# A change to a kernel

A Trainium2 kernel in Tile for eight cores. Each change is traced through the code before it is run; then its result is given, and at the end why.

## The reference

~~~python
import math
import jax, jax.numpy as jnp
from jax import lax
import numpy as np
D_MODEL = 1024
BATCH = 1
SEQ = 256
DEPTH = 2
N_MIXERS = 4
MIXER_WIDTH = D_MODEL // N_MIXERS
D_MIX = N_MIXERS * MIXER_WIDTH
GROUPS_PER_MIXER = 4
GROUP_DIM = MIXER_WIDTH // GROUPS_PER_MIXER
D_IN_PROJ = 8 * MIXER_WIDTH
SCONV_K = 3
SGU_CHUNK = 128
CCONV_K = 31
POOL_WINDOWS = (2, 4, 8, 16)
N_XATTN_HEADS = 4
XATTN_HEAD_DIM = D_MODEL // N_XATTN_HEADS
N_MEM = 256
D_FF = 2816
EPS = 1e-6
kernel_name = "hybrid_parallel_group_macaron_decoder"
def rmsnorm(x, g):
    xf = x.astype(jnp.float32)
    y = xf * lax.rsqrt(jnp.mean(xf * xf, axis=-1, keepdims=True) + EPS)
    return (y * g.astype(jnp.float32)).astype(x.dtype)
def layernorm(x, g, b=None):
    xf = x.astype(jnp.float32)
    mu = jnp.mean(xf, axis=-1, keepdims=True)
    var = jnp.mean(jnp.square(xf - mu), axis=-1, keepdims=True)
    y = (xf - mu) * lax.rsqrt(var + EPS) * g.astype(jnp.float32)
    if b is not None:
        y = y + b.astype(jnp.float32)
    return y.astype(x.dtype)
def swiglu_ffn(h, w_in, w_out):
    g, u = jnp.split(h @ w_in, 2, axis=-1)
    return (jax.nn.silu(g) * u) @ w_out
def causal_depthwise_conv(x, w):
    k = w.shape[0]
    return lax.conv_general_dilated(
        x, w[:, None, :].astype(x.dtype), window_strides=(1,), padding=((k - 1, 0),),
        dimension_numbers=("NWC", "WIO", "NWC"), feature_group_count=x.shape[-1])
def mixer_short_conv(bg, cg, xt, conv_w):
    return bg * causal_depthwise_conv(cg * xt, conv_w)
def mixer_spatial_gating(u, v, norm_g, w_s, b_s):
    bsz, s, _ = v.shape
    vn = layernorm(v, norm_g)
    vr = vn.reshape(bsz, s // SGU_CHUNK, SGU_CHUNK, GROUPS_PER_MIXER, GROUP_DIM)
    w_causal = jnp.tril(w_s)
    mixed = jnp.einsum("hts,bcshd->bcthd", w_causal.astype(vr.dtype), vr)
    mixed = mixed + b_s.T[None, None, :, :, None].astype(vr.dtype)
    return u * mixed.reshape(bsz, s, MIXER_WIDTH)
def mixer_conformer_conv(a, g, conv_w, ln_g, ln_b):
    y = a * jax.nn.sigmoid(g)
    y = causal_depthwise_conv(y, conv_w)
    y = layernorm(y, ln_g, ln_b)
    return jax.nn.silu(y)
def mixer_multiscale_pool(w, pool_w, pool_scale):
    bsz, s, _ = w.shape
    wf = w.astype(jnp.float32)
    cs = jnp.cumsum(wf, axis=1)
    pos = jnp.arange(s, dtype=jnp.int32)
    outs = []
    for gi, k in enumerate(POOL_WINDOWS):
        sl = slice(gi * GROUP_DIM, (gi + 1) * GROUP_DIM)
        csg = cs[:, :, sl]
        shifted = jnp.pad(csg, ((0, 0), (k, 0), (0, 0)))[:, :s]
        count = jnp.minimum(pos + 1, k).astype(jnp.float32)[None, :, None]
        outs.append((csg - shifted) / count - wf[:, :, sl])
    pooled = jnp.stack(outs, axis=2).astype(w.dtype)
    y = jnp.einsum("bsgc,gcd->bsgd", pooled, pool_w)
    return y.reshape(bsz, s, MIXER_WIDTH) * pool_scale
def cross_attention(h, m, wq, wkv, wo):
    bsz, s, _ = h.shape
    q = (h @ wq).reshape(bsz, s, N_XATTN_HEADS, XATTN_HEAD_DIM)
    k, v = jnp.split(m @ wkv, 2, axis=-1)
    k = k.reshape(bsz, N_MEM, N_XATTN_HEADS, XATTN_HEAD_DIM)
    v = v.reshape(bsz, N_MEM, N_XATTN_HEADS, XATTN_HEAD_DIM)
    scores = jnp.einsum("bshd,bmhd->bhsm", q, k).astype(jnp.float32) / math.sqrt(XATTN_HEAD_DIM)
    p = jax.nn.softmax(scores, axis=-1).astype(v.dtype)
    o = jnp.einsum("bhsm,bmhd->bshd", p, v).reshape(bsz, s, D_MODEL)
    return o @ wo
def setup_float32(seed: int = 0) -> dict:
    key = jax.random.key(0)
    ks = iter(jax.random.split(key, 32))
    L, D, W = DEPTH, D_MODEL, MIXER_WIDTH
    def nrm(shape, fan_in):
        return jax.random.normal(next(ks), shape, jnp.float32) * (fan_in ** -0.5)
    def gain(shape):
        return 1.0 + 0.02 * jax.random.normal(next(ks), shape, jnp.float32)
    def small(shape):
        return 0.02 * jax.random.normal(next(ks), shape, jnp.float32)
    return {
        "x": jax.random.normal(next(ks), (BATCH, SEQ, D), jnp.float32),
        "mem": jax.random.normal(next(ks), (BATCH, N_MEM, D), jnp.float32),
        "norm_ffn1": gain((L, D)),
        "ffn1_w_in": nrm((L, D, 2 * D_FF), D),
        "ffn1_w_out": nrm((L, D_FF, D), D_FF),
        "norm_mix": gain((L, D)),
        "mix_w_in": nrm((L, D, D_IN_PROJ), D),
        "sconv_w": nrm((L, SCONV_K, W), SCONV_K),
        "sgu_norm_g": gain((L, W)),
        "sgu_w": nrm((L, GROUPS_PER_MIXER, SGU_CHUNK, SGU_CHUNK), SGU_CHUNK),
        "sgu_b": gain((L, GROUPS_PER_MIXER, SGU_CHUNK)),
        "cconv_w": nrm((L, CCONV_K, W), CCONV_K),
        "cconv_ln_g": gain((L, W)),
        "cconv_ln_b": small((L, W)),
        "pool_w": nrm((L, len(POOL_WINDOWS), GROUP_DIM, GROUP_DIM), GROUP_DIM),
        "pool_scale": gain((L, W)),
        "mix_w_out": nrm((L, D_MIX, D), D_MIX),
        "norm_xattn": gain((L, D)),
        "norm_mem": gain((L, D)),
        "xattn_wq": nrm((L, D, D), D),
        "xattn_wkv": nrm((L, D, 2 * D), D),
        "xattn_wo": nrm((L, D, D), D),
        "norm_ffn2": gain((L, D)),
        "ffn2_w_in": nrm((L, D, 2 * D_FF), D),
        "ffn2_w_out": nrm((L, D_FF, D), D_FF),
        "norm_final": gain((D,)),
    }
def reference_float32(x, mem, norm_ffn1, ffn1_w_in, ffn1_w_out, norm_mix, mix_w_in, sconv_w,
              sgu_norm_g, sgu_w, sgu_b, cconv_w, cconv_ln_g, cconv_ln_b, pool_w, pool_scale,
              mix_w_out, norm_xattn, norm_mem, xattn_wq, xattn_wkv, xattn_wo,
              norm_ffn2, ffn2_w_in, ffn2_w_out, norm_final):
    W = MIXER_WIDTH
    split_points = [W, 2 * W, 3 * W, 4 * W, 5 * W, 6 * W, 7 * W]
    for l in range(DEPTH):
        x = x + 0.5 * swiglu_ffn(rmsnorm(x, norm_ffn1[l]), ffn1_w_in[l], ffn1_w_out[l])
        h = rmsnorm(x, norm_mix[l])
        z = h @ mix_w_in[l]
        a_b, a_c, a_x, b_u, b_v, c_a, c_g, d_w = jnp.split(z, split_points, axis=-1)
        y_a = mixer_short_conv(a_b, a_c, a_x, sconv_w[l])
        y_b = mixer_spatial_gating(b_u, b_v, sgu_norm_g[l], sgu_w[l], sgu_b[l])
        y_c = mixer_conformer_conv(c_a, c_g, cconv_w[l], cconv_ln_g[l], cconv_ln_b[l])
        y_d = mixer_multiscale_pool(d_w, pool_w[l], pool_scale[l])
        y = jnp.concatenate([y_a, y_b, y_c, y_d], axis=-1)
        x = x + y @ mix_w_out[l]
        x = x + cross_attention(rmsnorm(x, norm_xattn[l]), rmsnorm(mem, norm_mem[l]),
                                xattn_wq[l], xattn_wkv[l], xattn_wo[l])
        x = x + 0.5 * swiglu_ffn(rmsnorm(x, norm_ffn2[l]), ffn2_w_in[l], ffn2_w_out[l])
    return rmsnorm(x, norm_final)
_drawn_inputs = setup_float32
def setup_float32(seed=0):
    import zlib
    import numpy as np
    out = dict(_drawn_inputs(seed))
    spreads = {}
    factors = {'norm_ffn1': 4.308,
     'sgu_norm_g': 8.0,
     'sgu_b': 5.839,
     'cconv_ln_g': 8.0,
     'cconv_ln_b': 8.0,
     'pool_scale': 6.34,
     'norm_xattn': 8.0,
     'norm_mem': 8.0,
     'norm_ffn2': 6.785,
     'norm_final': 2.798}
    for name, (base, spread) in spreads.items():
        noise = np.random.default_rng([zlib.crc32(name.encode()), seed]).standard_normal(out[name].shape)
        drawn = base * np.exp(spread * noise) if base else spread * noise
        out[name] = __import__('jax').numpy.asarray(drawn.astype(out[name].dtype))
    for name, factor in factors.items():
        out[name] = (out[name] * factor).astype(out[name].dtype)
    return out
def setup_inputs():
    return {k: jnp.asarray(v).astype(jnp.bfloat16) for k, v in setup_float32(0).items()}
def reference(**inputs):
    out = reference_float32(**{k: v.astype(jnp.float32) for k, v in inputs.items()})
    return jax.tree.map(lambda v: v.astype(jnp.bfloat16), out)
~~~

## The kernel

This version passes the check below. Parts that the changes do not touch are left out, as marked.

~~~python
import ml_dtypes
import numpy as np
import concourse.bass as bass
from concourse import mybir
ALL = ("core_a", "core_b", "hbm")
PAIR = ("core_a", "core_b")
BF = mybir.dt.bfloat16
HF = mybir.dt.float16
F32 = mybir.dt.float32
AF = mybir.ActivationFunctionType
OP = mybir.AluOpType
AX = mybir.AxisListType
GROUPS = [list(range(8))]
EPS = 1e-6
L = 2
def input_shard_spec():
    return {
        "ffn1_w_out": (None, ALL, None),
        "ffn2_w_out": (None, ALL, None),
        "norm_mix": (None, ALL),
        "norm_xattn": (None, ALL),
        "norm_ffn2": (None, ALL),
# ... lines 23 to 34 left out
def _bands():
    b = np.zeros((8, 128, 3, 128), np.float32)
    s, t = np.arange(128)[:, None], np.arange(128)[None, :]
    for c in range(8):
        k = (2, 4, 8, 16)[c // 2]
        inside = ((t - s >= 0) & (t - s < k)).astype(np.float32)
        b[c, :, 0] = inside / np.minimum(t + 1, k) - (s == t)
        b[c, :, 1] = inside / k - (s == t)
        b[c, :, 2] = (t - s + 128 < k) / k
    return b
def _free(ap):
    n = 1
    for d in ap.shape[1:]:
        n *= d
    return n
class _Clock:
    def __init__(self):
        self.free, self.ready, self.read, self.war, self.bank = {}, {}, {}, {}, {}
        self.uses, self.room = {}, {"b": 4, "s": 3}
    def at(self, a, eng=None):
        parts = self.ready.get(a.tensor.name)
        if not parts:
            return 0.0
        hit = parts.get(a.offset)
        if hit is not None and hit[2] == tuple(a.shape):
            parts = {0: hit}
        return max(t + (0.0 if eng is None else 0.17 if e != eng else 0.06) for t, e, _ in parts.values())
    def put(self, a, t, eng):
        self.ready.setdefault(a.tensor.name, {})[a.offset] = (t, eng, tuple(a.shape))
    def run(self, eng, cost, outs, ins):
        t = max(
            [self.free.get(eng, 0.0)]
            + [self.at(a, eng) for a in ins]
            + [self.war.get(a.tensor.name, 0.0) for a in outs]
        )
# ... lines 70 to 83 left out
    def move(self, dst, src, size, issue):
        if src:
            q, t = "X", max(self.at(a) for a in src) + 0.55
            t += 0.4 if self.free.get("D", 0.0) > t else 0.0
        else:
            q, t = ("D" if size > 65536 else "C"), issue
            t += 0.6 if q == "C" and size > 8192 and self.free.get("D", 0.0) > t else 0.0
        t = max(t, self.free.get(q, 0.0)) + size / 345e3
        self.free[q] = t
        for a in dst:
            self.put(a, t + (0.4 if src else 1.4), "D")
    def when(self, aps):
        return max([0.0] + [self.at(a) for a in aps])
    def cost(self, eng, op, outs, ins, kw):
        n = _free(outs[0])
# ... lines 99 to 116 left out
                def emit(*args, **kw):
                    r = call(*args, **kw)
                    named = [kw[k] for k in ("out", "accum_out") if k in kw]
                    outs = named or [args[0]]
                    rest = list(args if named else args[1:]) + [v for k, v in kw.items() if k not in ("out", "accum_out")]
                    ins = [a for a in rest if hasattr(a, "tensor")]
                    if op == "dma_start":
                        clock.free[eng] = clock.free.get(eng, 0.0) + 0.55
                        clock.move(outs, [], min(65536, outs[0].shape[0] * 2 * _free(outs[0])), clock.free[eng])
                    else:
                        clock.run(eng, clock.cost(eng, op, outs, ins, kw), outs, ins)
                    return r
                return emit
        return Tap()
def _merge(clock, streams, busy):
    live = [[t0, i, g, None, 0, "P", ""] for i, (t0, g) in enumerate(streams)]
    done = {}
    while live:
# ... lines 135 to 151 left out
        if v[0] == "bulk":
            s[4] = v[1]
        elif v[0] == "set":
            done[v[1]] = s[0]
        elif v[0] == "wait":
            s[3] = v[1]
        elif v[0] == "at":
            s[0] = max(s[0], v[1])
        else:
            s[5], s[6] = v[0][0], v[0][1:]
            s[0] = max(s[0], clock.when(v[1:]) + 0.15) if len(v) > 1 else s[0]
def kernel(tc, ins, outs):
    nc = tc.nc
    out = outs[0]
    pid = nc.partition_id()
    eye = np.eye(128, dtype=np.float32)
    c_id = nc.inline_tensor(eye.astype(ml_dtypes.bfloat16), name="c_id")
    c_idh = nc.inline_tensor(eye.astype(np.float16), name="c_idh")
    c_f32 = nc.inline_tensor(
        np.concatenate([eye, np.tile(np.eye(32, dtype=np.float32), (4, 1)), np.tril(np.ones((128, 128), np.float32))], axis=1),
        name="c_f32",
    )
    c_band = nc.inline_tensor(_bands(), name="c_band")
    E = mybir.EngineType
    with (
        tc.sbuf_pool(name="wp", bufs=1) as wp,
        tc.sbuf_pool(name="cp", bufs=1) as cp,
        tc.sbuf_pool(name="ap", bufs=2) as ap,
        tc.psum_pool(name="pb", bufs=4) as pb,
        tc.psum_pool(name="psm", bufs=3) as psm,
        tc.psum_pool(name="pw", bufs=1) as pwarm,
        tc.manual_schedule(engines={E.PE, E.Activation, E.DVE}),
    ):
        clock = _Clock()
        slots = {"big": [], "sm": []}
        def psum(pool, shape, dt, name, uses):
            t = pool.tile(shape, dt, name=name + "_", tag=name)
            n = t[:].tensor.name
            k = 4 if name == "big" else 3
            if len(slots[name]) >= k:
                clock.war[n] = clock.read.get(slots[name][-k], 0.0) + 0.1
            slots[name].append(n)
            clock.uses[n] = uses
            clock.room[name[0]] -= uses > 0
            return t
        def big(shape, dt=F32, uses=1):
            return psum(pb, shape, dt, "big", uses)
        def sm(shape, dt=F32, uses=1):
            return psum(psm, shape, dt, "sm", uses)
        V, S, G, T = (clock.tap(e, o) for e, o in (("V", nc.vector), ("A", nc.scalar), ("G", nc.gpsimd), ("P", nc.tensor)))
        pace = []
        def wload(dst, src, depth=3):
            i = nc.sync.dma_start(out=dst, in_=src)
            if len(pace) >= depth:
                tc.add_manual_dep(
                    i.ins,
                    pace[-depth].ins.name,
                    mybir.DependencyInfo(mybir.DependencyClass.Sync, mybir.DependencyReason.DATA),
                    reason="pace",
                )
            pace.append(i)
            clock.free["SP"] = max(clock.free.get("SP", 0.6), clock.free.get("D", 0.0) - 0.8 * depth) + 0.45
            clock.move([dst], [], dst.shape[0] * 2 * _free(dst), clock.free["SP"])
        def cload(shape, src, dt=BF, name=None, eng=None):
            t = cp.tile(shape, dt, name=name)
            (eng or nc.gpsimd).dma_start(out=t[:], in_=src)
            return t
        w1i, w1o = {}, {}
        wzraw = {}
        def load_zraw(l, depth=2):
            t = wp.tile([128, 2048], BF, name=f"wzraw{l}", tag="wzraw")
            wload(t[:, 0:1024], ins["mix_w_in"][l][:, 0:1024], depth)
            wload(t[:, 1024:2048], ins["mix_w_in"][l][:, 1024:2048], depth)
            wzraw[l] = t
        def load_ffn(key, l, nm, step=4, depth=3):
            t = wp.tile([128, 8, 2, 352], BF, name=f"wi_{key}", tag="wi", bufs=3)
            src = ins[nm + "_w_in"][l].rearrange("(k p) n -> p k n", p=128)
            for k in range(0, 8, step):
                for j in range(2):
                    wload(t[:, k : k + step, j, :], src[:, k : k + step, bass.ds(pid * 352 + 2816 * j, 352)], depth)
            w1i[key] = t
            if key == (0, 0):
                load_zraw(0, depth)
            o = wp.tile([128, 3, 1024], BF, name=f"wo_{key}", tag="wof", bufs=3)
            so = ins[nm + "_w_out"][l]
            for t3 in range(2):
                wload(o[:, t3, :], so[128 * t3 : 128 * t3 + 128, :], depth)
            wload(o[:96, 2, :], so[256:352, :], depth)
            w1o[key] = o
        def gload(dst, src):
            G.dma_start(out=dst, in_=src)
        xn = cp.tile([128, 2, 1024], BF, name="xn")
        nat1 = cp.tile([8, 128], BF, name="nat1")
        ident = cp.tile([128, 128], BF, name="ident")
        identh = cp.tile([128, 128], HF, name="identh")
        wload(xn[:, 0, :], ins["x"][0, 0:128, :])
        wload(ident[:], c_id[:])
        wload(nat1[:], ins["norm_ffn1"][0].rearrange("(k p) -> k p", p=128))
        wload(xn[:, 1, :], ins["x"][0, 128:256, :])
        onesb = cp.tile([128, 128], BF, name="onesb")
        V.memset(onesb[:], 1.0)
        neghalf = cp.tile([128, 2], F32, name="neghalf")
        V.memset(neghalf[:], -0.5)
        S.copy(neghalf[:], neghalf[:])
        S.dma_start(out=identh[:], in_=c_idh[:])
        load_ffn((0, 0), 0, "ffn1", step=2, depth=14)
        onesf = cp.tile([128, 128], F32, name="onesf")
        G.memset(onesf[:], 1.0)
        mean1k = cp.tile([128, 1], BF, name="mean1k")
        G.memset(mean1k[:], 1.0 / 1024)
        epsc = cp.tile([128, 1], F32, name="epsc")
        G.memset(epsc[:], EPS)
        natg = cp.tile([24, 128], BF, name="natg")
        G.memset(natg[:], 0.0)
        xown = cp.tile([128, 2, 128], BF, name="xown")
        praw = cp.tile([128, 2, 2, 128], BF, name="praw")
        G.memset(praw[:], 0.0)
        psc = cp.tile([128, 2, 256], BF, name="psc")
        pwall = cp.tile([128, 2, 256], HF, name="pwall")
        pw = {l: pwall[:, l, :].rearrange("p (g f) -> p g f", g=2) for l in range(L)}
        cf32 = cp.tile([128, 288], F32, name="cf32")
        identf, mask4, tril = cf32[:, 0:128], cf32[:, 128:160], cf32[:, 160:288]
        gf = cp.tile([128, 24], F32, name="gf")
        gh2 = cp.tile([128, 8], F32, name="gh2")
        gmix, gx, g2, g1own, gmem = gf[:, 0:2], gf[:, 2:4], gf[:, 4:6], gf[:, 6:7], gf[:, 8:24]
        natc = cp.tile([74, 32], BF, name="natc")
        G.memset(natc[:], 0.0)
        wcf = cp.tile([128, 2, 8], F32, name="wcf")
        G.memset(wcf[:], 0.0)
        cvf = cp.tile([32, 10], F32, name="cvf")
        wAs = {l: cvf[:, 3 * l : 3 * l + 3] for l in range(L)}
        lnhg = {l: cvf[:, 6 + l : 7 + l] for l in range(L)}
        lnhb = {l: cvf[:, 8 + l : 9 + l] for l in range(L)}
        swall = cp.tile([128, 2, 128], BF, name="swall")
        sgu1 = cp.tile([128, 2, 32], BF, name="sgu1")
        sgug = {l: sgu1[:, l, :] for l in range(L)}
        sgb1 = cp.tile([1, 2, 128], BF, name="sgb1")
        sgb = {l: sgb1[:, l, :] for l in range(L)}
        band = cp.tile([128, 3, 128], F32, name="band")
        gfin = cp.tile([128, 128], BF, name="gfin")
        def consts_a():
            for i, nm in enumerate(("norm_mix", "norm_xattn", "norm_ffn2")):
                gload(natg[2 * i : 2 * i + 2, :], ins[nm][:, :])
            gload(natg[6:7, :], ins["norm_ffn1"][1:2, bass.ds(pid * 128, 128)])
            gload(natg[8:24, :], ins["norm_mem"][:, :].rearrange("l (k p) -> (l k) p", p=128))
            gload(xown[:], ins["x"][0].rearrange("(h p) f -> p h f", p=128)[:, :, bass.ds(pid * 128, 128)])
            for g in range(4):
                o = 64 * (g % 2)
                gload(praw[o : o + 64, :, g // 2, o : o + 64], ins["pool_w"][:, g].rearrange("l c d -> c l d"))
            gload(psc[:], ins["pool_scale"][:, :].rearrange("(a l) f -> a l f", a=1).to_broadcast([128, 2, 256]))
        def consts_b():
            gload(cf32[:], c_f32[:])
            gload(natc[0:62, :], ins["cconv_w"][:, :, :].rearrange("l k c -> (l k) c"))
            gload(natc[64:70, :], ins["sconv_w"][:, :, :].rearrange("l k c -> (l k) c"))
            gload(natc[70:72, :], ins["cconv_ln_g"][:, :])
            gload(natc[72:74, :], ins["cconv_ln_b"][:, :])
            gload(swall[:], ins["sgu_w"][:, 0].rearrange("l t s -> t l s"))
            gload(sgu1[:], ins["sgu_norm_g"][:, :].rearrange("(a l) c -> a l c", a=1).to_broadcast([128, 2, 32]))
            gload(sgb1[:], ins["sgu_b"][:, 0, :].rearrange("(a l) t -> a l t", a=1))
            gload(band[:], c_band[bass.ds(pid, 1), :, :, :].rearrange("a p m c -> (a p) m c"))
        def gains():
            p = sm([128, 24], BF)
            T.transpose(p[:], natg[:], ident[0:24, 0:24])
            yield "V", p[:]
            V.tensor_copy(gf[:], p[:])
            V.tensor_scalar(out=gh2[:], in0=gf[:, 0:8], scalar1=0.5, scalar2=None, op0=OP.mult)
            yield "Ps", gf[:], natc[:]
        def taps():
            p = sm([32, 74], BF, 6)
            T.transpose(p[:], natc[:], ident[0:74, 0:74])
            yield "V", p[:]
            pv = p[:, 0:62].rearrange("c (l k) -> c l k", l=2)
            for i in range(4):
                if i:
                    src, dst = pv[:, :, i - 1 : i + 28 : 4], wcf[32 * i : 32 * i + 32, :, 0:8]
                else:
                    src, dst = pv[:, :, 3:28:4], wcf[0:32, :, 1:8]
                V.tensor_scalar(out=dst, in0=src, scalar1=0.5, scalar2=None, op0=OP.mult)
            V.tensor_copy(cvf[:, 0:6], p[:, 64:70])
            V.tensor_scalar(out=cvf[:, 6:10], in0=p[:, 70:74], scalar1=0.5, scalar2=None, op0=OP.mult)
            yield "V", wcf[:], cvf[:]
        sguT, DC, DA = {}, {}, {}
        wz, wy, wq, wk, wv, wo = {}, {}, {}, {}, {}, {}
        Y4, A2 = {}, {}
        for l in range(L):
            Y4[l] = cp.tile([128, 31 + 256], HF, name=f"Y4{l}")
            A2[l] = cp.tile([32, 2 + 256], HF, name=f"A2{l}")
            G.memset(Y4[l][:, 0:31], 0.0)
            G.memset(A2[l][:, 0:2], 0.0)
        def prep_mix(l):
            DC[l] = cp.tile([128, 8, 32], BF, name=f"DC{l}")
            for m in range(8):
                V.tensor_scalar(out=DC[l][:, m, :], in0=mask4, scalar1=wcf[:, l, m : m + 1], scalar2=None, op0=OP.mult)
                if m % 2:
                    yield ("V",)
            DA[l] = cp.tile([32, 3, 32], BF, name=f"DA{l}")
            for m in range(3):
                V.tensor_scalar(out=DA[l][:, m, :], in0=mask4[0:32], scalar1=wAs[l][:, m : m + 1], scalar2=None, op0=OP.mult)
            G.tensor_mul(swall[:, l, :], swall[:, l, :], tril)
            yield "Ps", swall[:]
            p = sm([128, 128], BF)
            T.transpose(p[:], swall[:, l, :], ident[:])
            yield "A", p[:]
            sguT[l] = cp.tile([128, 128], BF, name=f"sguT{l}")
            S.copy(sguT[l][:], p[:])
        def prep_wz(l):
            zs = ap.tile([128, 8, 8, 32], HF, name="zs", tag="zsmg", bufs=1)
            raw = wzraw[l]
            yield "V", raw[:]
            for m, blk in ((0, 1), (1, 5), (2, 3), (3, 2), (4, 6), (5, 0), (7, 4)):
                src = raw[:, 256 * blk : 256 * blk + 256].rearrange("p (s n) -> p s n", s=8)
                V.tensor_copy(zs[:, :, m, :], src)
                yield ("V",)
            if l == 0:
                yield "V", praw[:], psc[:]
                V.tensor_mul(pwall[:], praw[:].rearrange("p l g f -> p l (g f)"), psc[:])
            yield "Ps", raw[:]
            for gp in range(2):
                p = sm([128, 128], BF)
                T.transpose(p[:], raw[:, 1792 + 128 * gp : 1920 + 128 * gp], ident[:])
                yield "A", p[:]
                wdT = ap.tile([128, 128], HF, name="wdT")
                S.copy(wdT[:], p[:])
                yield "Ps", wdT[:], pwall[:]
                q = sm([128, 128])
                T.matmul(q[:], lhsT=wdT[:], rhs=pw[l][:, gp, :], start=True, stop=True)
                yield "V", q[:]
                V.tensor_copy(zs[:, 4 * gp : 4 * gp + 4, 6, :], q[:].rearrange("p (s n) -> p s n", s=4))
                yield "Ps", zs[:]
            wz[l] = wp.tile([128, 8, 256], HF, name=f"wz{l}")
            with tc.collective(replica_groups=GROUPS, shared_outs=[wz[l][:]], sems=1, stream="w") as cc:
                (recv,) = cc.sems
                inc = cc.remote_dma_broadcast_einops(
                    wz[l][:], zs[:].rearrange("p s m n -> p s (m n)"), remote_sem=recv, rearrange="R p S f -> S p R f"
                )
                cc.wait_inc(recv, inc, acquire=[wz[l][:]])
            clock.move([wz[l][:]], [zs[:]], 2 << 18, 0.0)
            yield "Ps", wz[l][:]
            yield ("set", ("wz", l))
        def load_wy(l):
            wy[l] = wp.tile([128, 8, 128], BF, name=f"wy{l}")
            src = ins["mix_w_out"][l].rearrange("(m r n) f -> m n r f", m=4, r=8)
            for m in range(4):
                wload(wy[l][32 * m : 32 * m + 32, :, :], src[m], 4)
        def load_kv(l):
            wk[l] = wp.tile([128, 8, 256], BF, name=f"wk{l}", tag="wk")
            wv[l] = wp.tile([128, 8, 128], BF, name=f"wv{l}", tag="wv")
            skv = ins["xattn_wkv"][l].rearrange("(k p) n -> p k n", p=128)
            hd = (pid // 2) * 256
            for k in (0, 4):
                wload(wk[l][:, k : k + 4, :], skv[:, k : k + 4, bass.ds(hd, 256)], 2)
            for k in (0, 4):
                wload(wv[l][:, k : k + 4, :], skv[:, k : k + 4, bass.ds(pid * 128 + 1024, 128)], 2)
        def load_attn(l):
            wq[l] = wp.tile([128, 8, 256], BF, name=f"wq{l}")
            wo[l] = wp.tile([128, 8, 128], BF, name=f"wo{l}")
            sq = ins["xattn_wq"][l].rearrange("(k p) n -> p k n", p=128)
            hd = (pid // 2) * 256
            for k in (0, 4):
                wload(wq[l][:, k : k + 4, :], sq[:, k : k + 4, bass.ds(hd, 256)], 2)
            so = ins["xattn_wo"][l].rearrange("(k p) n -> p k n", p=128)
            for k in (0, 4):
                wload(wo[l][:, k : k + 4, :], so[:, k : k + 4, :], 2)
        rst, xg, xs, xsg = {}, {}, {}, {}
        def rstd_of(ms, h, name):
            r = ap.tile([128, 1], F32, name=f"rst{name}{h}", bufs=2)
            G.tensor_tensor(out=r[:], in0=ms, in1=neghalf[:, 0:1], op=OP.pow)
            return r
        g1all = cp.tile([128, 8], F32, name="g1all")
        idle = pwarm.tile([128, 128], F32, name="idle")
        def busy(n):
            for _ in range(n):
                T.matmul(idle[:], lhsT=onesb[:], rhs=onesb[:], start=True, stop=True)
        def warm():
            busy(26)
            p = sm([128, 8], BF)
            T.transpose(p[:], nat1[:], ident[0:8, 0:8])
            V.tensor_copy(g1all[:], p[:])
        def start(h):
            ps_ = [(sm if q > 1 else big)([128, 2, 128], BF, 4) for q in range(4)]
            for k in range(8):
                T.transpose(ps_[k // 2][:, k % 2, :], xn[:, h, 128 * k : 128 * k + 128], ident[:])
            yield "A", ps_[0][:]
            xh = ap.tile([128, 8, 128], HF, name=f"xg{h}", bufs=2)
            xl = ap.tile([128, 8, 128], HF, name=f"xl{h}", bufs=1)
            xg[h] = [xh, xl]
            for k in range(8):
                S.activation(out=xh[:, k, :], in_=ps_[k // 2][:, k % 2, :], func=AF.Copy, scale=g1all[:, k : k + 1])
            first_rstd(h)
            for k in range(8):
                V.scalar_tensor_tensor(
                    out=xl[:, k, :], in0=ps_[k // 2][:, k % 2, :], scalar=g1all[:, k : k + 1], in1=xh[:, k, :], op0=OP.mult, op1=OP.subtract
                )
            yield "P", xh[:]
        def first_rstd(h):
            junk = ap.tile([128, 1024], BF, name="junk", bufs=1)
            ssq = ap.tile([128, 1], F32, name="ssq0")
            S.activation(out=junk[:], in_=xn[:, h, :], func=AF.Square, scale=1.0 / 32, accum_out=ssq[:])
            G.tensor_tensor(out=ssq[:], in0=ssq[:], in1=epsc[:], op=OP.add)
            rst[h] = rstd_of(ssq[:], h, "x")
        def own(h):
            p2 = sm([128, 128], BF)
            T.transpose(p2[:], xown[:, h, :], ident[:])
            yield "V", p2[:]
            xs[h] = ap.tile([128, 128], F32, name=f"xs{h}", bufs=2)
            V.tensor_copy(xs[h][:], p2[:])
            xsg[h] = ap.tile([128, 128], F32, name=f"xsg{h}", bufs=2)
            V.tensor_scalar(out=xsg[h][:], in0=xs[h][:], scalar1=gmix[:, 0:1], scalar2=None, op0=OP.mult)
        def update_and_gather(h, psum, mult, gcol, gm, gnext, P=1):
            snd = ap.tile([128, 128], HF, name=f"snd{h}", bufs=1)
            V.scalar_tensor_tensor(out=snd[:], in0=psum, scalar=gm, in1=xsg[h][:], op0=OP.mult, op1=OP.add)
            xnew = ap.tile([128, 128], F32, name=f"xs{h}", bufs=2)
            V.scalar_tensor_tensor(out=xnew[:], in0=psum, scalar=mult, in1=xs[h][:], op0=OP.mult, op1=OP.add)
            if P == 2:
                snl = ap.tile([128, 128], HF, name=f"snl{h}", bufs=1)
                V.scalar_tensor_tensor(out=snl[:], in0=xnew[:], scalar=gcol, in1=snd[:], op0=OP.mult, op1=OP.subtract)
            sq = ap.tile([128, 128], BF, name=f"sq{h}")
            S.activation(out=sq[:], in_=xnew[:], func=AF.Square)
            xs[h] = xnew
            xgn = [ap.tile([128, 8, 128], HF, name=f"xg{h}", bufs=2)]
            if P == 2:
                xgn.append(ap.tile([128, 8, 128], HF, name=f"xl{h}", bufs=1))
            sqr = ap.tile([128, 8, 1], F32, name=f"sqr{h}", bufs=2)
            sqs = ap.tile([128, 1], F32, name=f"sqs{h}")
            yield "Ps", sq[:]
            pq = sm([128, 1])
            T.matmul(pq[:], lhsT=sq[:], rhs=mean1k[:], start=True, stop=True)
# ... lines 479 to 490 left out
            if gnext is not None:
                xsg[h] = ap.tile([128, 128], F32, name=f"xsg{h}", bufs=2)
# ... lines 493 to 496 left out
        def get_rstd(h):
            tot = ap.tile([128, 1], F32, name=f"tot{h}")
            V.tensor_reduce(out=tot[:], in_=sqr_of[h][:].rearrange("p r a -> p (r a)"), axis=AX.X, op=OP.add)
            rst[h] = rstd_of(tot[:], h, "x")
        sqr_of = {}
        def gather(h, src, name):
            dst = ap.tile([128, 8, 128], HF, name=f"{name}{h}", tag=f"ex{h}", bufs=2)
            with tc.collective(replica_groups=GROUPS, shared_outs=[dst[:]], sems=1, stream=h) as cc:
                (recv,) = cc.sems
                inc = cc.remote_dma_broadcast_einops(dst[:], src, remote_sem=recv, repeat="R p f -> S p R f")
                cc.wait_inc(recv, inc, acquire=[dst[:]])
            clock.move([dst[:]], [src], 1 << 18, 0.0)
            return dst
        CH = ((0, 128), (128, 128), (256, 96))
        def ffn(h, key, res):
            wi, w2 = w1i[key], w1o[key]
            x = xg[h]
            P = len(x)
            rh = ap.tile([128, 2], F32, name=f"rh{h}")
            th = ap.tile([128, 352], F32, name=f"th{h}")
            a = ap.tile([128, 352], F32, name=f"a{h}", bufs=1)
            hb = ap.tile([128, 352], HF, name=f"hb{h}")
            hT = ap.tile([128, 3, 128], HF, name=f"hT{h}")
            Q = 2 if key == (0, 0) else 1
            part = [ap.tile([128, 8, 128], HF, name=f"part{h}_{q}", tag=f"part{h}" if q == 0 else f"snx{h}", bufs=1) for q in range(Q)]
            po = {}
            def scales():
                r = rst[h]
                V.tensor_scalar(out=rh[:, 0:1], in0=r[:], scalar1=0.5, scalar2=None, op0=OP.mult)
                V.tensor_scalar(out=rh[:, 1:2], in0=rh[:, 0:1], scalar1=r[:], scalar2=None, op0=OP.mult)
            def act(t):
                o, n = CH[t]
                S.activation(out=th[:, o : o + n], in_=gu[t][:, 0, :], func=AF.Tanh, scale=rh[:, 0:1])
            def mul(t):
                o, n = CH[t]
                V.scalar_tensor_tensor(out=a[:, o : o + n], in0=th[:, o : o + n], scalar=1.0, in1=gu[t][:, 0, :], op0=OP.add, op1=OP.mult)
                V.scalar_tensor_tensor(out=hb[:, o : o + n], in0=gu[t][:, 1, :], scalar=rh[:, 1:2], in1=a[:, o : o + n], op0=OP.mult, op1=OP.mult)
            def flip(t):
                o, n = CH[t]
                pt = sm([128, 128], HF)
                T.transpose(pt[:n, :], hb[:, o : o + n], identh[:])
                S.copy(hT[:n, t, :], pt[:n, :])
            def outp(t, q):
                n = CH[t][1]
                if t == 0 and q == 0:
                    for i in range(2):
                        po[i] = big([128, 4, 128], uses=Q)
                T.matmul(
                    po[q][:].rearrange("p a b -> p (a b)"),
                    lhsT=hT[:n, t, :],
                    rhs=w2[:n, t, 512 * q : 512 * q + 512],
                    start=(t == 0),
                    stop=(t == 2),
                )
            def mms(t, ks):
                for k in ks:
                    mm(t, [k])
                    if k % 2 or P == 2:
                        yield ("P",)
            gu = {}
            def mm(t, ks):
                o, n = CH[t]
                if t not in gu:
                    gu[t] = big([128, 2, n], uses=3)
                for k in ks:
                    for p in range(P):
                        T.matmul(gu[t][:], lhsT=x[p][:, k, :], rhs=wi[:, k, :, o : o + n], start=(k + p == 0), stop=(k == 7 and p == P - 1))
            def span(t):
                return slice(CH[t][0], CH[t][0] + CH[t][1])
            yield ("bulk", 1)
            yield ("Pbbb" if key == (0, 0) and h == 0 else "Pb",)
            if key == (0, 0) and h == 0:
# ... lines 569 to 579 left out
                for t in range(3):
                    yield "Ps", hb[:, span(t)]
                    flip(t)
            else:
                yield from mms(0, range(8))
                if key != (0, 0):
                    yield "V", sqr_of[h][:]
                    get_rstd(h)
                yield ("Pb",)
                yield from mms(1, range(8))
                yield "V", rst[h][:]
                scales()
                act(0)
                act(1)
                yield ("Pb",)
                yield from mms(2, range(4))
                mul(0)
                yield ("P",)
                yield from mms(2, range(4, 8))
                act(2)
                mul(1)
                for t in range(3):
                    yield ("Psbb" if t == 1 else "Ps"), hb[:, span(t)]
                    flip(t)
                    if t == 0:
# ... lines 605 to 625 left out
            got = [ap.tile([128, 8, 128], HF, name=f"got{h}_{q}", tag=f"ex{h}" if q == 0 else f"gl{h}", bufs=2 - q) for q in range(Q)]
# ... lines 627 to 633 left out
            for g, p_ in zip(got, part):
                clock.move([g[:]], [p_[:]], 1 << 18, 0.0)
            yield ("Ps", *[g[:] for g in got])
            res.append(got)
        def ffn_close(h, got, gcol, gm, gnext):
            yield ("Ps",)
            pr = sm([128, 128], uses=2)
            Q = len(got)
            for k in range(8 * Q):
                T.matmul(pr[:], lhsT=got[k // 8][:, k % 8, :], rhs=identh[:], start=(k == 0), stop=(k == 8 * Q - 1))
            yield "V", pr[:]
            yield from update_and_gather(h, pr[:], 0.5, gcol, gm, gnext)
        dprev = {}
        def mixer(h, l):
# ... lines 648 to 650 left out
            P = len(x)
# ... lines 652 to 662 left out
            dg = ap.tile([128, 128], F32, name="dg")
            yield ("Ps",)
            vp = sm([128, 64], uses=2)
            for k, p, a, b in kp:
                T.matmul(vp[:], lhsT=x[p][:, k, :], rhs=w[:, k, 192:256], start=a, stop=b)
            yield "V", r[:]
            V.tensor_scalar(out=dg[:], in0=identf, scalar1=r[:], scalar2=None, op0=OP.mult)
            yield "Ps", dg[:]
            pr = sm([128, 128])
            T.matmul(pr[:], lhsT=onesf[:], rhs=dg[:], start=True, stop=True)
            Rb = ap.tile([128, 128], F32, name="Rb")
            S.copy(Rb[:], pr[:])
            yield "V", Rb[:]
            ZD = F32 if l == 0 else HF
            z2 = ap.tile([96, 128], ZD, name="z2", tag=f"z2{l}")
            V.tensor_mul(z2[:], z2p[:], Rb[0:96, :])
            z1 = ap.tile([96, 128], ZD, name="z1", tag=f"z1{l}")
            V.tensor_mul(z1[:], z1p[:], Rb[0:96, :])
            th = ap.tile([32, 128], ZD, name="thg", tag=f"thg{l}")
            S.activation(out=th[:], in_=z2[32:64, :], func=AF.Tanh, scale=0.5)
            st = ap.tile([128, 4], F32, name=f"st{h}")
            vs = ap.tile([128, 32], F32, name=f"vs{h}")
            jk = ap.tile([128, 32], F32, name="jk")
            S.activation(out=vs[:], in_=vp[:, 32:64], func=AF.Copy, scale=r[:], accum_out=st[:, 0:1])
            S.activation(out=jk[:], in_=vs[:], func=AF.Square, scale=1.0 / 16, accum_out=st[:, 1:2])
            Y = Y4[l]
# ... lines 689 to 691 left out
            for i in range(3):
                V.tensor_copy(Y[32 * i : 32 * i + 32, 28 + 3 - i + c0 : 28 + 3 - i + c0 + 128], y0)
            yield ("set", ("Y", l, h))
            if h:
                yield ("wait", ("Y", l, 0))
            yield "Ps", Y[:]
            pc = sm([128, 32])
            for m in range(8):
                T.matmul(pc[:], lhsT=Y[:, c0 + 4 * m : c0 + 4 * m + 128], rhs=DC[l][:, m, :], start=(m == 0), stop=(m == 7))
            yield "A", pc[:]
            cs = ap.tile([128, 32], F32, name=f"cs{h}")
            S.activation(out=cs[:], in_=pc[:], func=AF.Copy, accum_out=st[:, 2:3])
            S.activation(out=jk[:], in_=cs[:], func=AF.Square, scale=1.0 / 16, accum_out=st[:, 3:4])
            str_ = ap.tile([128, 8, 4], F32, name=f"str{h}")
# ... lines 706 to 709 left out
            y = ap.tile([128, 128], HF, name=f"y{h}")
            A = A2[l]
            V.tensor_mul(A[:, 2 + c0 : 130 + c0], z1[0:32, :], z2[0:32, :])
            dn = ap.tile([128, 32], F32, name=f"dn{h}", bufs=2)
            S.activation(out=dn[:], in_=vp[:, 0:32], func=AF.Copy, scale=r[:])
            dprev[l, h] = dn
            clock.move([str_[:]], [st[:]], 16384, 0.0)
            yield ("set", ("A", l, h))
            if h:
                yield ("wait", ("A", l, 0))
            yield "Pss", A[:], dn[:]
            pa = sm([32, 128])
# ... lines 722 to 731 left out
            s4 = ap.tile([128, 4], F32, name="s4")
            V.tensor_reduce(out=s4[:], in_=str_[:].rearrange("p r s -> p s r"), axis=AX.X, op=OP.add)
            mu2 = ap.tile([128, 2], F32, name="mu2")
            V.scalar_tensor_tensor(out=mu2[:], in0=s4[:, 0:4:2], scalar=1.0 / 65536, in1=s4[:, 0:4:2], op0=OP.mult, op1=OP.mult)
            var = ap.tile([128, 2], F32, name="var")
            V.scalar_tensor_tensor(out=var[:], in0=s4[:, 1:4:2], scalar=EPS, in1=mu2[:], op0=OP.add, op1=OP.subtract)
            rs = ap.tile([128, 2], F32, name="rs")
            G.tensor_tensor(out=rs[:], in0=var[:], in1=neghalf[:], op=OP.pow)
            mu = ap.tile([128, 2], F32, name="mu")
            V.tensor_scalar(out=mu[:], in0=s4[:, 0:4:2], scalar1=1.0 / 256, scalar2=None, op0=OP.mult)
            yield "V", rs[:]
            cn = ap.tile([128, 32], HF, name="cn")
            V.tensor_scalar(out=cn[:], in0=cs[:], scalar1=mu[:, 1:2], scalar2=rs[:, 1:2], op0=OP.subtract, op1=OP.mult)
            vn = ap.tile([128, 32], F32, name="vn")
            V.tensor_scalar(out=vn[:], in0=vs[:], scalar1=mu[:, 0:1], scalar2=rs[:, 0:1], op0=OP.subtract, op1=OP.mult)
            vg = ap.tile([128, 32], HF, name="vg")
            V.tensor_mul(vg[:], vn[:], sgug[l])
            yield "Ps", cn[:], vg[:]
            pt = sm([32, 128], HF)
            T.transpose(pt[:], cn[:], identh[:])
            yield "Vs", pt[:]
            cv = ap.tile([32, 128], F32, name="cv")
            V.tensor_scalar(out=cv[:], in0=pt[:], scalar1=lnhg[l], scalar2=lnhb[l], op0=OP.mult, op1=OP.add)
            ct = ap.tile([32, 128], F32, name="ct")
# ... lines 756 to 762 left out
            yg = gather(h, y[:], "yg")
            yield "Ps", yg[:]
            pr = sm([128, 128], uses=2)
            for k in range(8):
                T.matmul(pr[:], lhsT=wy[l][:, k, :], rhs=yg[:, k, :], start=(k == 0), stop=(k == 7))
            yield "V", pr[:]
            yield from update_and_gather(h, pr[:], 1.0, gx[:, l : l + 1], gx[:, l : l + 1], g2[:, l : l + 1], P=2 if l == 0 else 1)
        KT, VV = {}, {}
        memT = cp.tile([128, 8, 256], BF, name="memT")
        Rm = cp.tile([128, 256], F32, name="Rm")
        rm = {}
        mnt = {}
        def load_mem():
            mn = cp.tile([128, 2, 1024], BF, name="mn")
            for h in range(2):
                wload(mn[:, h, :], ins["mem"][0, 128 * h : 128 * h + 128, :], 2)
            mnt[0] = mn
        def prep_mem():
            mn = mnt[0]
            yield "A", mn[:]
            for h in range(2):
                junk = ap.tile([128, 1024], BF, name="junk", bufs=1)
                ssq = ap.tile([128, 1], F32, name="ssqm")
# ... lines 786 to 796 left out
                dg = ap.tile([128, 128], F32, name="dg")
                V.tensor_scalar(out=dg[:], in0=identf, scalar1=rm[h][:], scalar2=None, op0=OP.mult)
                yield "Ps", dg[:]
                pr = sm([128, 128])
                T.matmul(pr[:], lhsT=onesf[:], rhs=dg[:], start=True, stop=True)
# ... lines 802 to 804 left out
        def prep_kv(l):
            P = 2 if l == 0 else 1
            mg = ap.tile([128, P, 8, 256], HF, name="mg", tag="zsmg", bufs=1)
            for k in range(8):
# ... lines 809 to 813 left out
                yield ("A",)
            yield "Ps", mg[:], wk[l][:], wv[l][:]
            KT[l] = cp.tile([128, 2, P, 256], HF, name=f"KT{l}")
            VV[l] = cp.tile([128, 2, 128], HF, name=f"VV{l}")
            for d in range(2):
# ... lines 819 to 825 left out
                kf = ap.tile([128, 256], F32, name="kf", bufs=1)
                V.tensor_mul(kf[:], p[:], Rm[:])
                S.copy(KT[l][:, d, 0, :], kf[:])
                if P == 2:
                    yield "V", KT[l][:]
                    V.tensor_sub(KT[l][:, d, 1, :], kf[:], KT[l][:, d, 0, :])
                yield ("Ps",)
            yield "Ps", KT[l][:]
            yield ("set", ("k", l))
            for m in range(2):
                p = sm([128, 128])
# ... lines 837 to 839 left out
                S.activation(out=VV[l][:, m, :], in_=p[:], func=AF.Copy, scale=rm[m][:])
                yield ("Ps",)
            yield "P", VV[l][:]
            yield ("set", ("v", l))
        def attn(h, l):
            x = xg[h]
            P = len(x)
            pq = sm([128, 2, 128], uses=P)
            for d in range(2):
                for k in range(8):
                    for p in range(P):
                        T.matmul(pq[:, d, :], lhsT=wq[l][:, k, 128 * d : 128 * d + 128], rhs=x[p][:, k, :], start=(k + p == 0), stop=(k == 7 and p == P - 1))
                if d == 0:
                    yield "V", sqr_of[h][:]
                    get_rstd(h)
                    r = rst[h]
                    yield ("P",)
            yield "A", pq[:]
            sc = ap.tile([128, 2], F32, name="sc")
            qT = ap.tile([128, P, 2, 128], HF, name="qT", tag=f"qT{P}", bufs=2)
            S.copy(qT[:, 0], pq[:])
            if P == 2:
                V.tensor_sub(qT[:, 1], pq[:], qT[:, 0])
            yield "Ps", qT[:]
            yield ("wait", ("k", l))
            ps = sm([128, 256], uses=2)
            terms = [(d, a, b) for a, b in ((0, 0), (0, 1), (1, 0))[: 3 if P == 2 else 1] for d in range(2)]
            for i, (d, a, b) in enumerate(terms):
                T.matmul(ps[:], lhsT=qT[:, a, d, :], rhs=KT[l][:, d, b, :], start=(i == 0), stop=(i == len(terms) - 1))
            V.tensor_scalar(out=sc[:, 0:1], in0=r[:], scalar1=1.0 / 16, scalar2=None, op0=OP.mult)
            yield "V", ps[:]
            mx = ap.tile([128, 1], F32, name="mx")
            V.tensor_reduce(out=mx[:], in_=ps[:], axis=AX.X, op=OP.max)
            V.tensor_scalar(out=sc[:, 1:2], in0=mx[:], scalar1=sc[:, 0:1], scalar2=-1.0, op0=OP.mult, op1=OP.mult)
            yield "A", sc[:]
            pe = ap.tile([128, 256], F32, name="pe")
            sm_ = ap.tile([128, 2], F32, name="sm_")
            S.activation(out=pe[:], in_=ps[:], func=AF.Exp, bias=sc[:, 1:2], scale=sc[:, 0:1], accum_out=sm_[:, 0:1])
            yield "V", sm_[:]
            V.reciprocal(sm_[:, 1:2], sm_[:, 0:1])
            pn = ap.tile([128, 256], HF, name="pn")
            V.tensor_scalar(out=pn[:], in0=pe[:], scalar1=sm_[:, 1:2], scalar2=None, op0=OP.mult)
            yield "Ps", pn[:]
            pt = sm([128, 2, 128], HF)
            for m in range(2):
                T.transpose(pt[:, m, :], pn[:, 128 * m : 128 * m + 128], identh[:])
            yield "V", pt[:]
            pT = ap.tile([128, 2, 128], HF, name="pT")
            V.tensor_copy(pT[:], pt[:])
            yield "Ps", pT[:]
            yield ("wait", ("v", l))
            po = sm([128, 128])
            for m in range(2):
                T.matmul(po[:], lhsT=VV[l][:, m, :], rhs=pT[:, m, :], start=(m == 0), stop=(m == 1))
            yield "A", po[:]
            o = ap.tile([128, 128], HF, name=f"o{h}")
            S.copy(o[:], po[:])
            og = gather(h, o[:], "og")
            yield "Ps", og[:]
            pr = sm([128, 128], uses=2)
            for k in range(8):
                T.matmul(pr[:], lhsT=wo[l][:, k, :], rhs=og[:, k, :], start=(k == 0), stop=(k == 7))
            yield "V", pr[:]
            yield from update_and_gather(h, pr[:], 1.0, g2[:, l : l + 1], g2[:, l : l + 1], g1own if l == 0 else None)
        def final(h, got):
            yield ("Pss",)
            px = sm([128, 128])
            T.transpose(px[:], xs[h][:], identf)
            xnat = ap.tile([128, 128], F32, name="xnat")
            S.copy(xnat[:], px[:])
            pr = sm([128, 128])
            for k in range(8):
                T.matmul(pr[:], lhsT=identh[:], rhs=got[0][:, k, :], start=(k == 0), stop=(k == 7))
            yield "V", pr[:], xnat[:]
            xf = ap.tile([128, 128], F32, name="xf")
            V.scalar_tensor_tensor(out=xf[:], in0=pr[:], scalar=0.5, in1=xnat[:], op0=OP.mult, op1=OP.add)
            snd = ap.tile([128, 128], HF, name=f"snd{h}", bufs=1)
            V.tensor_mul(snd[:], xf[:], gfin[:])
            sqs = ap.tile([128, 1], F32, name=f"sqs{h}")
            jf = ap.tile([128, 128], F32, name="jf")
            S.activation(out=jf[:], in_=xf[:], func=AF.Square, scale=1.0 / 32, accum_out=sqs[:])
            V.tensor_scalar(out=sqs[:], in0=sqs[:], scalar1=EPS / 8, scalar2=None, op0=OP.add)
            xgn = ap.tile([128, 8, 128], HF, name=f"xg{h}", bufs=2)
            sqr = ap.tile([128, 8, 1], F32, name=f"sqr{h}", bufs=2)
            with tc.collective(replica_groups=GROUPS, shared_outs=[xgn[:], sqr[:]], sems=2, stream=h) as cc:
                i0 = cc.remote_dma_broadcast_einops(xgn[:], snd[:], remote_sem=cc.sems[0], repeat="R p f -> S p R f")
                i1 = cc.remote_dma_broadcast_einops(sqr[:], sqs[:], remote_sem=cc.sems[1], repeat="R p f -> S p R f")
                cc.wait_inc(cc.sems[0], i0, acquire=[xgn[:]])
                cc.wait_inc(cc.sems[1], i1, acquire=[sqr[:]])
            sqr_of[h] = sqr
            clock.move([xgn[:]], [snd[:]], 1 << 18, 0.0)
            clock.move([sqr[:]], [sqs[:]], 4096, 0.0)
            yield "V", sqr[:]
            get_rstd(h)
            yield "V", rst[h][:]
            of = ap.tile([128, 1024], BF, name="of", bufs=1)
            xv = xgn[:].rearrange("p a b -> p (a b)")
            V.tensor_scalar(out=of[:, 0:512], in0=xv[:, 0:512], scalar1=rst[h][:], scalar2=None, op0=OP.mult)
            S.activation(out=of[:, 512:1024], in_=xv[:, 512:1024], func=AF.Copy, scale=rst[h][:])
            nc.sync.dma_start(out=out[0, 128 * h : 128 * h + 128, :], in_=of[:])
        load_mem()
        load_kv(0)
        load_wy(0)
        load_attn(0)
        load_ffn((0, 1), 0, "ffn2", step=2, depth=2)
        def half(h):
            if h == 0:
                warm()
                consts_a()
            yield ("Pbbss",)
            yield from start(h)
            if h:
                consts_b()
                yield ("set", "consts")
            for l in range(L):
                got = []
                yield from ffn(h, (l, 0), got)
                if l == 0:
                    yield ("wait", "gains")
                    yield from own(h)
                yield ("set", ("ffn", l, 0, h))
                yield from ffn_close(h, got[0], gmix[:, l : l + 1], gh2[:, l : l + 1], gx[:, l : l + 1])
                yield ("wait", ("wz", l))
                yield ("wait", ("mix", l))
                yield from mixer(h, l)
                yield from attn(h, l)
                yield ("set", ("attn", l, h))
                got = []
                yield from ffn(h, (l, 1), got)
                if l == 0:
                    yield from ffn_close(h, got[0], g1own, gh2[:, 6:7], gmix[:, 1:2])
                else:
                    yield from final(h, got[0])
        def side_z():
            yield ("wait", "consts")
            yield from prep_wz(0)
            yield "Ps", natg[:]
            yield from gains()
            yield ("set", "gains")
            yield from taps()
            yield from prep_mix(0)
            yield ("set", ("mix", 0))
            load_zraw(1)
            load_ffn((1, 0), 1, "ffn1", step=2, depth=2)
            load_wy(1)
            load_attn(1)
        def side_kv():
            yield ("bulk", 2)
            yield ("wait", "consts")
            yield from prep_mem()
            yield ("wait", "gains")
            yield from prep_kv(0)
            load_kv(1)
            gload(gfin[:], ins["norm_final"][:].rearrange("(a f) -> a f", a=1).to_broadcast([128, 128]))
            load_ffn((1, 1), 1, "ffn2", step=2, depth=2)
            yield ("wait", ("attn", 0, 0))
            yield ("bulk", 0)
            yield from prep_wz(1)
            yield from prep_mix(1)
            yield ("set", ("mix", 1))
            yield ("bulk", 2)
            yield from prep_kv(1)
        _merge(clock, [(3.7, half(0)), (7.0, half(1)), (0.0, side_z()), (0.0, side_kv())], busy)
~~~

## The check

Each version is built for the chip and then run in the instruction-level simulator with its race detector on. The run must end, and the outputs must be finite and agree with the reference within bounds. A version can fail by a data race, a semaphore race, a deadlock, NaN or inf, wrong values, a read of memory that it has not written, or a refusal by the build. The simulator fills memory that was never written with NaN and refuses most reads of bytes that still belong to an earlier tile. Tile gives a tile its slot at its first write; tiles of one tag take their slots in the order in which the code first writes them, while other ready work may be reordered; a deadlock over slots is found when the kernel is built.

## Change 1, to the kernel above

~~~diff
--- before.py
+++ after.py
@@ -955,8 +955,7 @@
                 got = []
                 yield from ffn(h, (l, 0), got)
                 if l == 0:
-                    yield ("wait", "gains")
-                    yield from own(h)
+                    yield ("wait", ("own", h))
                 yield ("set", ("ffn", l, 0, h))
                 yield from ffn_close(h, got[0], gmix[:, l : l + 1], gh2[:, l : l + 1], gx[:, l : l + 1])
                 yield ("wait", ("wz", l))
@@ -971,11 +970,16 @@
                 else:
                     yield from final(h, got[0])
         def side_z():
-            yield ("wait", "consts")
-            yield from prep_wz(0)
             yield "Ps", natg[:]
             yield from gains()
             yield ("set", "gains")
+            for h in range(2):
+                yield "Ps", xown[:]
+                yield from own(h)
+                yield ("set", ("own", h))
+            yield ("wait", "consts")
+            yield from prep_wz(0)
+            yield "Ps", natc[:]
             yield from taps()
             yield from prep_mix(0)
             yield ("set", ("mix", 0))
~~~

### Trace

1. Diff, in order.
 - `half`: for `l == 0`, `wait "gains"` plus inline `own(h)` become `wait ("own", h)`. Touches `xs[h]`, `xsg[h]` and one "sm" PSUM tile.
 - `side_z`: `wait "consts"` and `prep_wz(0)` move below `gains()`. Touches `natg`, `gf`, `gh2`.
 - `side_z`: new loop over h = 0, 1 runs `own(h)` and sets `("own", h)`. Touches `xown`, `ident`, `gmix`, tags `xs0/xs1/xsg0/xsg1`.
 - `side_z`: new `yield "Ps", natc[:]` before `taps()`.

2. Hunk 1. Does every removed wait have a replacement? `own` reads `gmix`, a view of `gf`. `("own", h)` is set after `gains` is complete in the same stream, so `half` still meets `gf`, `xs` and `xsg` written before `ffn_close`. Both keys (0 and 1) are set, and nothing between them waits on a half. `gh2`, used in `ffn_close`, is also traced earlier. This hunk closes.

3. Slots for `own`. `xs{h}` and `xsg{h}` have `bufs=2`, and each gets one tile here, well before `update_and_gather` allocates the next. The PSUM tile is `[128, 128]` BF, transposed from a BF source, and VectorE reads it. The new `yield "Ps", xown[:]` asks for one small slot, as its "s" letter encodes. No excess demand appears.

4. `taps()` and `prep_mix(0)`. They read `natc`, `cf32` and `swall`, loaded by `consts_b`. `wait "consts"` still stands ahead of them, and it is set after `consts_b()` in `half(1)`. That closes, as does `prep_wz(0)` with `praw` and `psc`, loaded by `consts_a`, which `half(0)` has called by then if "consts" also implies it (step 8).

5. Hunk 2, `gains()`. Who writes `natg` first? At set-up: `G.memset(natg[:], 0.0)`. The real gains come only from `consts_a()`: `gload(natg[2 * i : 2 * i + 2, :], ...)`, `gload(natg[6:7, :], ...)`, `gload(natg[8:24, :], ...)`. `consts_a()` is called inside `half(0)`, on its first advance, after `warm()`. So the code order of stream advances decides whether the transpose is traced before or after those loads. `yield "Ps", natg[:]` only consults `clock.when`, and the memset already gives `natg` a ready time, so it cannot hold for a DMA not yet issued.

6. Which stream advances first? `_merge(clock, [(3.7, half(0)), (7.0, half(1)), (0.0, side_z()), (0.0, side_kv())], busy)`. Each stream carries its start time in `s[0]`. The selection lines of `_merge` are left out. The printed `s[0] = max(s[0], clock.when(...) + 0.15)` shows that `s[0]` is a time; with earliest-first selection `side_z` at 0.0 precedes `half(0)` at 3.7. Formerly its first yield was `wait "consts"`, which blocked it regardless; that block is gone.

7. By hand. First advance of `side_z`: yields on `natg`, whose time is that of a few GpSimd memsets near zero. Next advance: `T.transpose(p[:], natg[:], ident[0:24, 0:24])`. `ident` in the clock: SP issue 0.6 + 0.45 + 0.45 = 1.5; the first `xn` load holds "D" until 1.05 + 0.76 = 1.81, so 1.5 + 0.6 + 0.095 = 2.2, plus 1.4 = 3.6. The PE start is at least 3.6 + 0.17 = 3.77, so `yield "V", p[:]` moves `side_z` past 3.92. Now `half(0)` at 3.7 is earlier: `warm()` and `consts_a()` are traced. The loads of `natg` therefore follow the transpose in code order, and Tile orders them as a write after a read. The transpose reads the memset zeros.

8. Could `own` read unwritten `xown`? By the times of step 7, `consts_a()` is traced between the transpose and the later `own(0)`, so `xown` is written first on that path. An unwritten read would need `side_z` to run further ahead. "consts" from `half(1)` (7.0) also comes after `half(0)`'s first advance.

9. What do zeros do? `gf` and `gh2` become zero: `gmix`, `gx`, `g2`, `g1own`, `gmem` are all 0. `snd` is psum × 0 + `xsg`, and `xsg` is `xs` × 0. Normalised inputs of the mixer, attention and later FFNs vanish. In the mixer's normalisation, variance falls to `EPS`, whose −0.5 power is finite; scores are 0 and `Exp` gives 1. `xs` keeps x and the first FFN, so the final rstd is finite. The output is finite but far off.

10. Forecast: no race arises, since Tile orders the accesses it traced. The certain-looking fault, given time-ordered selection, is `natg` transposed before its loads are traced, giving wrong values. An unwritten `xown` read ranks behind it, and a pass would need the unseen selection to advance `half(0)` first.

Verdict before the run: it gives wrong values (chance of passing: 14 in 100).

### Result

The version gave wrong values.

~~~text
AssertionError: relative error 1.237175e+00 > 2e-2
assert 1.237174998834132 < 0.02
~~~

## Trying a fix

Steps 5 to 7 already found it: moving `wait "consts"` below `gains()` leaves nothing that puts `consts_a()` before the transpose of `natg`. Zero gains fit the relative error 1.237175 against 2e-2. A trace-order wait is needed; it also covers `xown` for `own`.

~~~diff
--- before.py
+++ after.py
@@ -947,4 +947,5 @@
                 warm()
                 consts_a()
+                yield ("set", "consts_a")
             yield ("Pbbss",)
             yield from start(h)
@@ -971,4 +972,5 @@
                     yield from final(h, got[0])
         def side_z():
+            yield ("wait", "consts_a")
             yield "Ps", natg[:]
             yield from gains()
~~~

The transpose of `natg` and both calls of `own` are now traced after the loads in `consts_a()`, so Tile orders them as reads after writes. `half(0)` reaches the new set without waiting on another stream, so no cycle of waits appears. `gains` and `own` still precede `prep_wz(0)`, and each takes one small PSUM tile read once. The remaining risk is the left-out selection in `_merge`, whose new order could meet a slot cycle on the three small slots; that seems unlikely. Chance of passing: 87 in 100.

The patched version passed the check.

The run confirms that the transpose of `natg` has to be traced after `consts_a()`; the patched version was not run on a chip. The patch cures the fault: one set and one wait order the loads of `natg` and `xown` ahead of their readers. `gains()` and both `own` calls stay ahead of `wait "consts"`. Only a `side_z` start ahead of those loads is given up. Calling `consts_a()` during set-up would be another place. The forecast's doubt about slots guessed at left-out lines of `_merge`.

## Why change 1 failed

The deciding rule comes from the code and Tile's dependency tracking: a read depends on writes traced before it, and a load traced later is ordered behind the read as a write after a read. Before the change, `yield ("wait", "consts")` protected `gains()`, since `half(1)`, which starts at 7.0, sets that key after `half(0)`, which starts at 3.7, has begun; that order too rests on the left-out selection. A chip would compute the same wrong values (not run), because the program itself is wrong.

The trace in hindsight. Steps 5 to 7 decided it. The clock figures recount: `ident` is ready at 2.195 + 1.4 = 3.595, and the transpose starts at 3.765 at the earliest, so the V yield falls past 3.9, after `half(0)`'s 3.7.

Earliest-first selection in step 6 rested on left-out lines of `_merge`, as did the slot letters of step 3; finite wrong values agree with that selection. They also settle step 8: an unwritten `xown` read would have shown as NaN or a refused read. The patched version lacks that doubt, since its wait puts `consts_a()` ahead of `own` whatever the selection. Step 9 leaves out that `cconv_ln_b` still feeds the conformer mixer, which does not alter the outcome.

To carry over. When a reader is moved ahead of a wait in a set of merged generator streams, check that the buffer's real load is still traced before the reader; a memset placed earlier turns the mistake into finite zeros.
